# A change to a kernel

A Trainium2 kernel in Tile. Each change is traced through the code before it is run; then its result is given, and at the end why.

## The inputs

From the reference program:

~~~python
D_MODEL = 1024
BATCH = 1
SEQ = 256
DEPTH = 2
GRID_W = 64
CTX_LEN = 256
HEAD_DIM = 64
AXIS_DIM = HEAD_DIM // 2
ROPE_THETA = 10000.0
A_HEADS = 6
A_KV = 2
A_GROUP = A_HEADS // A_KV
C_HEADS = 6
C_KV = 2
C_GROUP = C_HEADS // C_KV
POOL_GROUPS = 4
POOL_CH = 64
POOL_WIDTH = POOL_GROUPS * POOL_CH
POOL_WINDOWS = (2, 4, 8, 16)
WINDOW = 128
Q_BLOCK = 128
BAND = Q_BLOCK + 2 * WINDOW
D_FF = 4 * D_MODEL
N_BRANCH = 3
A_QW = A_HEADS * HEAD_DIM
A_KVW = A_KV * HEAD_DIM
C_QW = C_HEADS * HEAD_DIM
C_KVW = C_KV * HEAD_DIM
IN_SPLITS = (A_QW, A_KVW, A_KVW, C_QW, C_KVW, C_KVW, POOL_WIDTH, D_MODEL, D_MODEL, D_MODEL)
IN_WIDTH = A_QW + 2 * A_KVW + C_QW + 2 * C_KVW + POOL_WIDTH + N_BRANCH * D_MODEL
EPS = 1e-6
NEG = -1e30
kernel_name = "hybrid_prefix_gqa_pool_window_block"
_drawn_inputs = setup_inputs
def setup_inputs(seed: int = 0) -> dict:
    key = jax.random.key(seed)
    ks = jax.random.split(key, 24)
    f32 = jnp.float32
    nrm = lambda k, shp, s: jax.random.normal(k, shp, f32) * s
    return {
        "x": nrm(ks[0], (BATCH, SEQ, D_MODEL), 1.0),
        "c": nrm(ks[1], (BATCH, D_MODEL), 1.0),
        "ctx": nrm(ks[2], (BATCH, CTX_LEN, D_MODEL), 1.0),
        "c_ctx": nrm(ks[3], (D_MODEL,), 1.0),
        "w_ada": nrm(ks[4], (DEPTH, D_MODEL, 6 * D_MODEL), 0.5 * D_MODEL ** -0.5),
        "b_ada": nrm(ks[5], (DEPTH, 6 * D_MODEL), 0.02),
        "norm1": 1.0 + nrm(ks[6], (DEPTH, D_MODEL), 0.1),
        "norm2": 1.0 + nrm(ks[7], (DEPTH, D_MODEL), 0.1),
        "w_in": nrm(ks[8], (DEPTH, D_MODEL, IN_WIDTH), D_MODEL ** -0.5),
        "q_norm_a": 1.0 + nrm(ks[9], (DEPTH, HEAD_DIM), 0.1),
        "k_norm_a": 1.0 + nrm(ks[10], (DEPTH, HEAD_DIM), 0.1),
        "q_norm_c": 1.0 + nrm(ks[11], (DEPTH, HEAD_DIM), 0.1),
        "k_norm_c": 1.0 + nrm(ks[12], (DEPTH, HEAD_DIM), 0.1),
        "sink_c": nrm(ks[13], (DEPTH, C_HEADS), 0.5),
        "w_pool": nrm(ks[14], (DEPTH, POOL_GROUPS, POOL_CH, POOL_CH), POOL_CH ** -0.5),
        "pool_scale": 1.0 + nrm(ks[15], (DEPTH, POOL_WIDTH), 0.1),
        "w_br_a": nrm(ks[16], (DEPTH, A_QW, D_MODEL), A_QW ** -0.5),
        "w_br_b": nrm(ks[17], (DEPTH, POOL_WIDTH, D_MODEL), POOL_WIDTH ** -0.5),
        "w_br_c": nrm(ks[18], (DEPTH, C_QW, D_MODEL), C_QW ** -0.5),
        "w_out": nrm(ks[19], (DEPTH, D_MODEL, D_MODEL), D_MODEL ** -0.5),
        "w_mlp1": nrm(ks[20], (DEPTH, D_MODEL, D_FF), D_MODEL ** -0.5),
        "w_mlp2": nrm(ks[21], (DEPTH, D_FF, D_MODEL), D_FF ** -0.5),
    }
def setup_inputs(seed=0):
    import zlib
    import numpy as np
    out = dict(_drawn_inputs(seed))
    spreads = {}
    factors = {'ctx': 3.212,
     'q_norm_a': 8.0,
     'k_norm_a': 8.0,
     'q_norm_c': 8.0,
     'k_norm_c': 8.0,
     'sink_c': 8.0,
     'pool_scale': 2.729}
    for name, (base, spread) in spreads.items():
        noise = np.random.default_rng([zlib.crc32(name.encode()), seed]).standard_normal(out[name].shape)
        drawn = base * np.exp(spread * noise) if base else spread * noise
        out[name] = __import__('jax').numpy.asarray(drawn.astype(out[name].dtype))
    for name, factor in factors.items():
        out[name] = (out[name] * factor).astype(out[name].dtype)
    return out
~~~

## The kernel

This version passes the check below. Parts that the changes do not touch are left out, as marked.

~~~python
from contextlib import ExitStack
import concourse.bass as bass
import concourse.tile as tile
from concourse import mybir
from concourse.masks import make_identity
from concourse._compat import with_exitstack
F32 = mybir.dt.float32
F32R = mybir.dt.float32r
AF = mybir.ActivationFunctionType
ALU = mybir.AluOpType
AX = mybir.AxisListType
PSUM = bass.MemoryType.PSUM
P = 128
D = 1024
KD = D // P
DEPTH = 2
NLAT, NCTX = 256, 256
HD = 64
NH, NKV, NG = 6, 2, 3
DFF = 4096
EPS = 1e-6
SCALE = HD ** -0.5
NEG = -1e30
POOL_WINDOWS = (2, 4, 8, 16)
W_STAGE_BUFS = 3
W_HL_BUFS = 4
B_BUFS = 70
ATT_LANES = 3
ADA_PAUSE = 0.3
STA_BUFS = 2
ADA_SLACK = 5.0
QK_SLACK = 2.0
ATT_SLACK = 0.5
PV_SLACK = 0.3
CHUNKS = (
# ... lines 36 to 39 left out
    def __init__(self):
        self.t = None
class _Engine:
    IN = ("in_", "in0", "in1", "scalar", "scalar1", "scalar2", "scale", "bias")
    def __init__(self, flow, eng, fixed, per):
        self._f, self._e, self._fixed, self._per = flow, eng, fixed, per
        self._gaps, self._end = [], 0.0
    def _place(self, at, cost):
        for i, (a, b) in enumerate(self._gaps):
            start = max(a, at)
            if start + cost <= b:
                self._gaps[i : i + 1] = [g for g in ((a, start), (start + cost, b)) if g[1] - g[0] > 0.05]
                return start
        start = max(self._end, at)
        if start - self._end > 0.05:
            self._gaps = [g for g in self._gaps if g[1] > self._f.now - 20] + [(self._end, start)]
        self._end = start + cost
        return start
# ... lines 58 to 85 left out
    def __init__(self, flow, eng):
        self._f, self._e = flow, eng
    def _step(self, out, lhsT, rhs, cost):
        f = self._f
        f.now = max(f.now, f.ready(lhsT, rhs)) + cost
        f.wrote(out, f.now + 0.2)
        f.used(f.now, lhsT, rhs)
    def matmul(self, out, lhsT, rhs, start, stop):
        size = 1
        for d in out.shape[1:]:
            size *= d
        self._step(out, lhsT, rhs, max(0.108, size / 2400))
        t = self._f.now
        got = self._e.matmul(out, lhsT, rhs, start=start, stop=stop)
        self._f.log.append((got, t))
        return got
    def transpose(self, out, in_, identity):
        self._step(out, in_, identity, 0.108)
        return self._e.transpose(out, in_, identity)
class _Flow:
    POW = 70.0
    def __init__(self):
        self.made = []
        self.log = []
        self.now = 0.0
        self.dma = 0.0
        self.threads = []
        self.count = 0
        self.times = {}
        self.uses = {}
        self.rings = {}
    @staticmethod
    def _blocks(ap):
        dims = [tuple(d) for d in ap.ap]
        c0 = ap.offset % dims[0][0] if dims[0][0] else 0
        c1 = c0 + sum((n - 1) * abs(st) for st, n in dims[1:])
        n = ap.tensor.name
        return [(n, b) for b in range(c0 // 128, c1 // 128 + 1)]
    def ready(self, *aps):
        return max([self.times.get(b, 0.0) for ap in aps for b in self._blocks(ap)], default=0.0)
    def wrote(self, ap, t):
        for b in self._blocks(ap):
            self.times[b] = max(t, self.times.get(b, 0.0))
    def used(self, t, *aps):
        for ap in aps:
            n = ap.tensor.name
            self.uses[n] = max(t, self.uses.get(n, 0.0))
    def ring(self, key, bufs, ap):
        r = self.rings.setdefault(key, [])
        if len(r) >= bufs:
            t = self.uses.get(r[-bufs], 0.0) + 0.1
            for b in self._blocks(ap):
                self.times[b] = t
        r.append(ap.tensor.name)
    def loaded(self, ap, nbytes):
        self.dma = max(self.dma, self.ready(ap) - 1.5) + nbytes / 360e3 + 0.05
        self.wrote(ap, self.dma + 1.9)
    def set(self, ev, *aps):
        ev.t = max(self.ready(*aps), 0.0) if aps else self.now
    def spawn(self, gen, prio):
        self.count += 1
        self.threads.append([prio, self.count, gen, self.now])
    def run(self):
        while self.threads:
            best, soon = None, None
            for th in self.threads:
                at = th[3].t if isinstance(th[3], _Event) else th[3]
                if at is None:
                    continue
                if at <= self.now:
                    if best is None or th[:2] < best[:2]:
                        best = th
                elif soon is None or at < soon:
                    soon = at
            if best is None:
                assert soon is not None, "threads wait for each other"
                self.now = soon
                continue
            try:
                got = next(best[2])
            except StopIteration:
                self.threads.remove(best)
                continue
            best[3] = self.now if got is None else got
P_NORM, P_ATT, P_SIDE, P_ADA, P_MAIN = 0, 1, 2, 4, 5
@with_exitstack
def kernel_body(ctx: ExitStack, tc: tile.TileContext, a: dict, out: bass.AP):
    nc = tc.nc
    fl = _Flow()
    V = _Engine(fl, nc.vector, 0.07, 1.04e-3)
    S = _Engine(fl, nc.scalar, 0.1, 0.83e-3)
    G = _Engine(fl, nc.gpsimd, 0.2, 2.2e-3)
    PE = _TensorEngine(fl, nc.tensor)
    cp = ctx.enter_context(tc.tile_pool(name="cp", bufs=1))
    wp = ctx.enter_context(tc.tile_pool(name="wp", bufs=W_STAGE_BUFS))
    bp = ctx.enter_context(tc.tile_pool(name="bp", bufs=B_BUFS))
    sp = ctx.enter_context(tc.tile_pool(name="sp", bufs=8))
    pp = ctx.enter_context(tc.tile_pool(name="pp", bufs=8, space=PSUM))
    uid = [0]
    def nm(s):
        uid[0] += 1
        return f"{s}_{uid[0]}"
    def big(dt=F32, s="b"):
        t = bp.tile([P, 512], dt, tag="b", name=nm(s))
        fl.made.append((fl.now, t.tensor.name))
        return t
    tmp = big
    def small(w, s="s", bufs=8):
        return sp.tile([P, w], F32, tag=s, name=nm(s), bufs=bufs)
    def bank(s="ps"):
        return pp.tile([P, 512], F32, tag="ps", name=nm(s))
    def const(shape, dt, s):
        return cp.tile(shape, dt, tag=s, name=s)
    def load(dst, src):
        size = 4
        for d in dst.shape:
            size *= d
        fl.loaded(dst, size) if dst.space == bass.MemoryType.SB else None
        nc.sync.dma_start(out=dst, in_=src)
    class Stream:
        def __init__(self):
            self.todo, self.staged, self.ready = [], [], []
        def plan(self, src, nk, ncol):
            self.todo.append((src, nk, ncol))
        def _stage(self):
            if self.todo and len(self.staged) < 2:
                src, nk, ncol = self.todo.pop(0)
                st = wp.tile([P, 2048], F32, tag="st", name=nm("st"))
                fl.ring("st", W_STAGE_BUFS, st)
                v = st[:, : nk * ncol].rearrange("p (k n) -> p k n", k=nk)
                load(v, src)
                self.staged.append((v, nk, ncol))
                return True
            return False
        def _split(self):
# ... lines 221 to 223 left out
            res = []
            step = max(1, 1024 // ncol)
            for k0 in range(0, nk, step):
                kk = min(step, nk - k0)
                hi = wp.tile([P, 1024], F32R, tag="wh", name=nm("wh"), bufs=W_HL_BUFS)
                lo = wp.tile([P, 1024], F32R, tag="wl", name=nm("wl"), bufs=W_HL_BUFS)
# ... lines 230 to 238 left out
        def next(self):
            if not self.ready:
                self._split()
            res = self.ready.pop(0)
            if not self.ready and (self.staged or self.todo):
                self._split()
            while self._stage():
                pass
            return res
    ws = Stream()
    def use(chunk):
        return fl.ready(*chunk[0])
    def split_keep(src, nk, ncol, res, ev):
        st = wp.tile([P, 2048], F32, tag="st", name=nm("st"))
        fl.ring("st", W_STAGE_BUFS, st)
        v = st[:, : nk * ncol].rearrange("p (k n) -> p k n", k=nk)
        load(v, src)
        yield fl.ready(v)
        for c in range(0, ncol, 512):
            row = []
            for k in range(nk):
                hi, lo = big(F32R, "kh"), big(F32R, "kl")
                yield from hilo_steps(v[:, k, c : c + 512], hi, lo)
                row.append((hi, lo))
            res.append(row)
        fl.set(ev, *[q for row in res for p in row for q in p])
    def mm3(ps, lh, rh, start, stop):
        PE.matmul(ps, lh[0], rh[0], start=start, stop=False)
        PE.matmul(ps, lh[0], rh[1], start=False, stop=False)
        PE.matmul(ps, lh[1], rh[0], start=False, stop=stop)
    def hilo(src, hi, lo):
        S.copy(out=hi, in_=src)
        V.tensor_tensor(out=lo, in0=src, in1=hi.bitcast(F32), op=ALU.subtract)
    def hilo_steps(src, hi, lo):
        S.copy(out=hi, in_=src)
        yield fl.ready(hi)
        V.tensor_tensor(out=lo, in0=src, in1=hi.bitcast(F32), op=ALU.subtract)
    class Pair:
        def __init__(self, hi=None, lo=None):
            self.hi, self.lo, self.ev = hi, lo, _Event()
        def done(self):
            fl.set(self.ev, self.hi, self.lo)
        def cols(self, c):
            return self.hi[:, c], self.lo[:, c]
    def late(ev):
        return ev.t is None or ev.t > fl.now
    NT = 4
    x = [[None, None] for _ in range(NT)]
    x_ev = [[_Event(), _Event()] for _ in range(NT)]
    def load_x(t):
        src = a["x"][0] if t < 2 else a["ctx"][0]
        r = (t % 2) * P
        for n in range(2):
            x[t][n] = big(s="x")
            load(x[t][n], src[r : r + P, n * 512 : (n + 1) * 512])
            fl.set(x_ev[t][n], x[t][n])
    s_raw = const([P, KD, 2], F32, "s_raw")
    load(s_raw, a["cc"])
    b_col = const([P, DEPTH, 48], F32, "b_col")
    n_col = const([P, DEPTH, 2, KD], F32, "n_col")
    s_th = const([P, KD, 2], F32, "s_th")
    s_col = const([P, KD, 2], F32, "s_col")
    S.activation(s_th, s_raw, AF.Tanh, scale=0.5)
    V.scalar_tensor_tensor(out=s_col, in0=s_th, scalar=1.0, in1=s_raw, op0=ALU.add, op1=ALU.mult)
    V.tensor_scalar(out=s_col, in0=s_col, scalar1=0.5, scalar2=None, op0=ALU.mult)
    s4 = const([P, KD, 4], F32R, "s4")
    hilo(s_col, s4[:, :, 0:2], s4[:, :, 2:4])
    s2 = const([P, KD, 4], F32, "s2")
    G.memset(s2, 0.0)
    V.tensor_copy(out=s2[:, :, 0:2], in_=s_col)
    ident = const([P, P], F32, "ident")
    make_identity(nc, ident)
    neg_half = const([P, 4], F32, "neg_half")
    G.memset(neg_half, -0.5)
    mods, AB, ab_ev = {}, {}, {}
    for l in range(DEPTH):
        mods[l] = const([P, 4, 2, KD], F32, f"mod{l}")
        for which in range(2):
            for v in range(2 if (l, which) != (DEPTH - 1, 1) else 1):
                AB[l, which, v] = (const([P, KD], F32, f"A{l}{which}{v}"), mods[l][:, 2 * which, v])
                ab_ev[l, which, v] = [_Event(), _Event()]
    def finish_mod(l, which, vec, half):
        m = mods[l]
        c = slice(half * 4, half * 4 + 4)
        V.scalar_tensor_tensor(out=AB[l, which, vec][0][:, c], in0=m[:, 2 * which + 1, vec, c], scalar=1.0, in1=n_col[:, l, which, c], op0=ALU.add, op1=ALU.mult)
        fl.set(ab_ev[l, which, vec][half], AB[l, which, vec][0][:, c])
    first_w = {}
    def load_first(j):
        first_w[j] = []
        for kk in range(KD):
            t = big(s="w0")
            load(t, a["wada"][0, j, kk // 4, :, kk % 4])
            first_w[j].append(t)
    def ada_first(half):
        l = 0
        for typ in range(2):
            j = 2 * typ + half
            ps = bank("ada")
            for kk in range(KD):
                w = first_w[j][kk]
                yield fl.ready(w)
                if kk % 2 == 0:
                    PE.matmul(ps[:4], s2[:, kk], w, start=(kk == 0), stop=False)
                else:
                    hi, lo = big(F32R, "wh0"), big(F32R, "wl0")
                    yield from hilo_steps(w, hi, lo)
                    yield fl.ready(hi, lo)
                    PE.matmul(ps[:4], s4[:, kk], hi, start=False, stop=False)
                    PE.matmul(ps[:4], s4[:, kk], lo, start=False, stop=(kk == KD - 1))
            yield fl.ready(ps[:4])
            row = tmp(s="arow")
            S.copy(out=row[:4], in_=ps[:4])
            yield fl.ready(row[:4])
            pt = bank("adat")
            for i in range(4):
                PE.transpose(pt[:, i * 4 : i * 4 + 4], row[:4, i * P : (i + 1) * P], ident[:4, :4])
            yield fl.ready(pt[:, :16])
            ev = small(16, "adaev", 2)
            V.tensor_copy(out=ev, in_=pt[:, :16])
            e3 = ev.rearrange("p (i v) -> p v i", v=4)
            dst = mods[l][:, typ, :, half * 4 : half * 4 + 4]
            V.tensor_tensor(out=dst, in0=e3[:, 0:2], in1=e3[:, 2:4], op=ALU.add)
            bc = b_col[:, l, typ * 8 + half * 4 : typ * 8 + half * 4 + 4].unsqueeze(1).to_broadcast([P, 2, 4])
            V.tensor_tensor(out=dst, in0=dst, in1=bc, op=ALU.add)
        for v in range(2):
            finish_mod(l, 0, v, half)
    def ada_acc(l, j, vecs, accs):
        def fetch(h):
            st = wp.tile([P, 2, 512], F32, tag="sta", name=nm("sta"), bufs=STA_BUFS)
            fl.ring("sta", STA_BUFS, st)
            load(st, a["wada"][l, j, h // 2, :, 2 * (h % 2) : 2 * (h % 2) + 2])
            return st
        nxt = fetch(0)
        for h in range(4):
            st = nxt
            if h < 3:
                nxt = fetch(h + 1)
# ... lines 376 to 378 left out
            for k in range(2):
                kk = 2 * h + k
                for acc, vec in zip(accs, vecs):
                    sc = s_col[:, kk, vec : vec + 1]
                    if kk == 0:
                        V.tensor_scalar(out=acc, in0=st[:, k], scalar1=sc, scalar2=None, op0=ALU.mult)
                    else:
                        V.scalar_tensor_tensor(out=acc, in0=st[:, k], scalar=sc, in1=acc, op0=ALU.mult, op1=ALU.add)
                yield fl.ready(*accs) + ADA_PAUSE
    def ada_cols(l, which, vecs):
        for half in range(2):
            for typ in range(2):
                idx = 3 * which + typ
                accs = []
                yield from ada_acc(l, idx * 2 + half, vecs, accs)
                yield fl.now + ADA_SLACK
                for acc, vec in zip(accs, vecs):
                    pt = bank("act")
                    for i in range(4):
                        PE.transpose(pt[:, i * P : (i + 1) * P], acc[:, i * P : (i + 1) * P], ident)
                    dst = mods[l][:, 2 * which + typ, vec, half * 4 : half * 4 + 4]
                    V.tensor_reduce(out=dst, in_=pt.rearrange("p (i q) -> p i q", i=4), axis=AX.X, op=ALU.add)
                    c0 = idx * 8 + half * 4
                    V.tensor_tensor(out=dst, in0=dst, in1=b_col[:, l, c0 : c0 + 4], op=ALU.add)
            for v in vecs:
                finish_mod(l, which, v, half)
    rows, rows_ev = {}, {}
    for l in range(DEPTH):
        for i in (2, 5):
            rows[l, i] = [[None, None], [None, None]]
            rows_ev[l, i] = _Event()
    def ada_rows(l, idx, vecs, ones, factor):
        for half in range(2):
            accs = []
            yield from ada_acc(l, idx * 2 + half, vecs, accs)
            hl = []
            for acc in accs:
                ah, al = tmp(F32R, "ach"), tmp(F32R, "acl")
                hilo(acc, ah, al)
                hl.append((ah, al))
            yield fl.ready(*[q for p in hl for q in p]) + ADA_SLACK
            for (ah, al), vec in zip(hl, vecs):
                ps = bank("ar")
                PE.matmul(ps, ones, ah, start=True, stop=False)
                PE.matmul(ps, ones, al, start=False, stop=True)
                g = big(s="grow")
                c0 = idx * D + half * 512
                load(g, a["b_ada"][l : l + 1, c0 : c0 + 512].to_broadcast([P, 512]))
                V.scalar_tensor_tensor(out=g, in0=g, scalar=factor, in1=ps, op0=ALU.mult, op1=ALU.add)
                rows[l, idx][vec][half] = g
        fl.set(rows_ev[l, idx], *[g for r in rows[l, idx] for g in r if g is not None])
    for t in range(NT):
        load_x(t)
    load(b_col, a["bcol"])
    load(n_col, a["ncol"])
    load_first(0)
    load_first(2)
    identr = const([P, P], F32R, "identr")
    S.copy(out=identr, in_=ident)
    ones = {}
    for f in (0.5, 1.0):
        of = tmp(s="ones")
        G.memset(of[:, :P], f)
        ones[f] = const([P, P], F32R, f"ones{f}")
        S.copy(out=ones[f], in_=of[:, :P])
    rope = const([P, 2, 2, HD], F32, "rope")
    gains = const([P, DEPTH, 4, HD], F32, "gains")
    negsink = const([P, DEPTH, NH], F32, "negsink")
    sink = const([P, DEPTH, NH], F32, "sink")
    mask = const([P, 2, P], F32R, "mask")
    icnt = const([P, 2, NLAT], F32, "icnt")
    pscale = const([P, DEPTH, 2], F32, "pscale")
    def constants():
        load(rope, a["rope"])
        load(gains, a["gains"].to_broadcast([P, DEPTH, 4, HD]))
        load(sink, a["sink"].to_broadcast([P, DEPTH, NH]))
        V.tensor_scalar(out=negsink, in0=sink, scalar1=-1.0, scalar2=None, op0=ALU.mult)
        mst = tmp(s="mst")
        load(mst[:, : 2 * P], a["mask"])
        S.copy(out=mask, in_=mst[:, : 2 * P].rearrange("p (b k) -> p b k", b=2))
        load(icnt, a["icnt"])
        load(pscale, a["pscale"])
    def rms_scale(ss, n, width):
        V.tensor_scalar(out=ss, in0=ss, scalar1=1.0 / width, scalar2=EPS, op0=ALU.mult, op1=ALU.add)
        yield fl.ready(ss)
        G.tensor_tensor(out=ss, in0=ss, in1=neg_half[:, :n], op=ALU.pow)
    class Normed:
        def __init__(self):
            self.t = [(big(F32R, "hh"), big(F32R, "hl")) for _ in range(KD)]
            self.ev = [[_Event() for _ in range(KD)] for _ in range(2)]
        def __getitem__(self, k):
            return self.t[k]
    def norm_tile(t, xh):
# ... lines 472 to 481 left out
        for n in range(2):
            h = tmp(s="xh")
            V.tensor_scalar(out=h, in0=x[t][n], scalar1=r, scalar2=None, op0=ALU.mult)
            xh[n] = h
        fl.set(xh[2], *xh[:2])
    def norm(l, which, stream, hT, early=False):
        xh = [[None, None, _Event()] for _ in range(2)]
        for i in range(2):
            fl.spawn(norm_tile(2 * stream + i, xh[i]), P_NORM)
        if not early:
            yield ab_ev[l, which, stream][1]
        for i in range(2):
            yield xh[i][2]
        for k2 in range(0, KD, 2):
            ps = bank("xT")
            for kk in range(2):
                k = k2 + kk
                for i in range(2):
                    c = (k % 4) * P
                    PE.transpose(ps[:, kk * 256 + i * P : kk * 256 + (i + 1) * P], xh[i][k // 4][:, c : c + P], ident)
            fl.spawn(mod_out(l, which, hT, stream, k2, ps, early), P_NORM)
            yield
    def mod_out(l, which, hT, stream, k2, ps, early):
        A, B = AB[l, which, stream]
# ... lines 506 to 508 left out
        if early:
            src = big(s="xT")
            V.tensor_copy(out=src, in_=ps)
            yield ab_ev[l, which, stream][k2 // 4]
        ts_ = []
        for kk in range(2):
            k = k2 + kk
            v = src[:, kk * 256 : (kk + 1) * 256]
            S.activation(hT[k][0][:, cols], v, AF.Identity, scale=A[:, k : k + 1], bias=B[:, k : k + 1])
            t = tmp(s="h32")
            V.tensor_scalar(out=t[:, :256], in0=v, scalar1=A[:, k : k + 1], scalar2=B[:, k : k + 1], op0=ALU.mult, op1=ALU.add)
            ts_.append(t)
        for kk in range(2):
            hi, lo = hT[k2 + kk]
            yield fl.ready(hi[:, cols], ts_[kk][:, :256])
            V.tensor_tensor(out=lo[:, cols], in0=ts_[kk][:, :256], in1=hi[:, cols].bitcast(F32), op=ALU.subtract)
            fl.set(hT.ev[stream][k2 + kk], hi[:, cols], lo[:, cols])
    QA, KA, QC, KC = 0, 1, 2, 3
    def plan_layer(l):
        last = l == DEPTH - 1
        for c in CHUNKS[l]:
            ws.plan(a["win"][l, c], KD, 256)
        for n in range(2):
            for kh in range(2):
                ws.plan(a["wout"][l, n, kh], 4, 512)
        nblk = 1 if last else 2
        nc1 = 16 // nblk
        ng = 8 // nblk
        for blk in range(nblk):
            for c in range(nc1):
                ws.plan(a["w1"][l, blk * nc1 + c], KD, 256)
            for n in range(2):
                for _ in range(2 if (blk == nblk - 1 and n == 1 and not last) else 1):
                    for g in range(ng):
                        ws.plan(a["w2"][l, n, blk * ng + g], 4, 512)
    def layer(l, hT, hT_next):
        last = l == DEPTH - 1
        NQ = NLAT if last else NLAT + NCTX
        q_tiles = range(2 if last else 4)
        streams = range(1 if last else 2)
        tabs = []
        for kind in range(4):
            tb = cp.tile([P, 2, 2, HD], F32, tag=f"tab{kind}", name=f"tab{kind}_{l}")
            gb = gains[:, l, kind].unsqueeze(1).unsqueeze(1).to_broadcast([P, 2, 2, HD])
            G.tensor_tensor(out=tb, in0=rope, in1=gb, op=ALU.mult)
            tabs.append(tb)
        qst, kkt, vt, evs = {}, {}, {}, {}
        for br in "AC":
            for h in range(NH):
                evs["q", br, h] = _Event()
            for h in range(NKV):
                evs["k", br, h] = _Event()
            evs["o", br] = _Event()
        evs["o", "B"] = _Event()
        att = {"A": [None] * 3, "B": [None] * 2, "C": [None] * 3}
        def qk_norm(ps, c0, nh, kind, t, hi, lo, ev):
            w = nh * HD
            src = ps[:, c0 : c0 + w]
            yield fl.ready(src)
            sq = tmp(s="sq")
            S.activation(sq[:, :w], src, AF.Square)
            r = small(4, "qr", 12)
            rv = r[:, :nh]
            yield fl.ready(sq[:, :w])
            V.tensor_reduce(out=rv, in_=sq[:, :w].rearrange("p (h d) -> p h d", h=nh), axis=AX.X, op=ALU.add)
            yield fl.ready(rv)
            yield from rms_scale(rv, nh, HD)
            yield fl.ready(rv)
            z = tmp(s="z")
            zv = z[:, :w].rearrange("p (h d) -> p h d", h=nh)
            V.tensor_tensor(out=zv, in0=src.rearrange("p (h d) -> p h d", h=nh), in1=rv.unsqueeze(2).to_broadcast([P, nh, HD]), op=ALU.mult)
            yield fl.ready(z[:, :w])
            y = tmp(s="y")
            yv = y[:, :w].rearrange("p (h d) -> p h d", h=nh)
            if t >= 2:
                V.tensor_tensor(out=yv, in0=zv, in1=gains[:, l, kind].unsqueeze(1).to_broadcast([P, nh, HD]), op=ALU.mult)
            else:
                y2 = y[:, :w].rearrange("p (h d e) -> p h d e", h=nh, e=2)
                ms = []
                for e in range(2):
                    m = tmp(s="m")
                    mv = m[:, :w].rearrange("p (h d) -> p h d", h=nh)
                    V.tensor_tensor(out=mv, in0=zv, in1=tabs[kind][:, e, t].unsqueeze(1).to_broadcast([P, nh, HD]), op=ALU.mult)
                    ms.append(m)
                for e in range(2):
                    m2 = ms[e][:, :w].rearrange("p (h d e) -> p h d e", h=nh, e=2)
                    V.tensor_tensor(out=y2[:, :, :, e], in0=m2[:, :, :, 0], in1=m2[:, :, :, 1], op=ALU.add)
            yield fl.ready(y[:, :w])
            if len(hi.shape) == 4:
                yv = yv.unsqueeze(2).to_broadcast([P, nh, 2, HD])
            S.copy(out=hi.bitcast(F32R), in_=yv)
            yield fl.ready(hi)
            V.tensor_tensor(out=lo, in0=yv, in1=hi, op=ALU.subtract)
            fl.set(ev, lo)
        def proj(tiles, w, first=False):
            banks = {}
# ... lines 605 to 618 left out
        def proj_kv(br, first=False):
            w = ws.next()
            yield use(w)
            kind = KA if br == "A" else KC
            v = big(F32R, "v0"), big(F32R, "v1")
            vt[br] = [q.rearrange("p (t f) -> p t f", t=4) for q in v]
            sts, wait = [], []
            def split_v(ps, t):
                yield fl.ready(ps[:, P:256])
                for h in range(NKV):
                    yield from hilo_steps(ps[:, P + h * HD : P + (h + 1) * HD], vt[br][h][:, t, :HD], vt[br][h][:, t, HD:])
            for got in proj(range(4), w, first):
                if not isinstance(got, tuple):
# ... lines 632 to 635 left out
                sts.append(st)
                wait.append(_Event())
                fl.spawn(qk_norm(ps, 0, NKV, kind, t, st[:, :, 0], st[:, :, 1], wait[-1]), P_SIDE)
                fl.spawn(split_v(ps, t), P_SIDE)
                yield
            def finish():
                for ev in wait:
                    yield ev
                yield fl.now + QK_SLACK
                for h in range(NKV):
                    pair = []
                    for hl in range(2):
                        pt = bank("kT")
                        for t in range(4):
                            PE.transpose(pt[:, t * P : (t + 1) * P], sts[t][:, h, hl].rearrange("p e d -> p (e d)"), ident)
                        kk = big(F32R, "kk")
                        S.copy(out=kk, in_=pt)
                        pair.append(kk)
                        yield
                    kkt[br, h] = pair
                    fl.set(evs["k", br, h], *pair)
            fl.spawn(finish(), P_SIDE)
        def proj_q(segs):
            w = ws.next()
            yield use(w)
            sts, wait = [], []
            for got in proj(q_tiles, w):
# ... lines 663 to 667 left out
                sts.append(st)
                for c0, nh, kind, br, h0 in segs:
                    s = st[:, c0 // HD : c0 // HD + nh]
                    wait.append(_Event())
                    fl.spawn(qk_norm(ps, c0, nh, kind, t, s[:, :, 0], s[:, :, 1], wait[-1]), P_SIDE)
                yield
            def finish():
                for ev in wait:
                    yield ev
                yield fl.now + QK_SLACK
                for c0, nh, kind, br, h0 in segs:
                    for i in range(nh):
                        pt = bank("qT")
                        for t in q_tiles:
                            PE.transpose(pt[:, t * P : (t + 1) * P], sts[t][:, c0 // HD + i].rearrange("p e d -> p (e d)"), ident)
                        q = big(F32R, "q")
                        S.copy(out=q[:, :NQ], in_=pt[:, :NQ])
                        qst[br, h0 + i] = q
                        fl.set(evs["q", br, h0 + i], q[:, :NQ])
                        yield
            fl.spawn(finish(), P_SIDE)
        running = [0]
        parts = {}
        def attend_unit(br, h, s):
# ... lines 692 to 714 left out
            if lat:
                for i in range(2):
                    yield fl.ready(sc_[i])
                    V.tensor_reduce(out=mx[:, i : i + 1], in_=sc_[i], axis=AX.X, op=ALU.max)
            else:
                yield fl.ready(sc_bank)
                V.tensor_reduce(out=mx, in_=sc_bank.rearrange("p (i k) -> p i k", i=2), axis=AX.X, op=ALU.max)
            yield fl.ready(mx)
            neg = small(2, "neg")
            den = small(2, "den")
            if br == "C":
                V.tensor_scalar(out=neg, in0=mx, scalar1=-SCALE, scalar2=negsink[:, l, h : h + 1], op0=ALU.mult, op1=ALU.min)
                yield fl.ready(neg)
                es = small(2, "es")
                V.tensor_scalar(out=es, in0=neg, scalar1=sink[:, l, h : h + 1], scalar2=None, op0=ALU.add)
            else:
                V.tensor_scalar(out=neg, in0=mx, scalar1=-SCALE, scalar2=None, op0=ALU.mult)
                yield fl.ready(neg)
            ps_ = []
# ... lines 734 to 762 left out
            for b in range(nb):
# ... lines 764 to 771 left out
                PE.matmul(po[:, :256], vs, pl[:, c], start=False, stop=(b == nb - 1))
            fl.spawn(attend_end(br, h, s, po), P_ATT)
        def attend_end(br, h, s, po):
            pr = h // 2
# ... lines 776 to 779 left out
            half = tmp(s="oh")
            r = (h % 2) * HD
            cols = slice(s * 256, s * 256 + 256)
            S.copy(out=half[:HD, :256], in_=po[HD:, :256])
            yield fl.ready(half[:HD, :256])
            V.tensor_tensor(out=o32[r : r + HD, cols], in0=po[:HD, :256], in1=half[:HD, :256], op=ALU.add)
            yield fl.ready(o32[:, cols])
            parts[br, pr][1] += 1
            if parts[br, pr][1] == 2 * len(streams):
                oh, ol = big(F32R, "oh"), big(F32R, "ol")
                yield from hilo_steps(o32[:, :NQ], oh[:, :NQ], ol[:, :NQ])
                att[br][pr] = (oh, ol)
                if all(q is not None for q in att[br]):
                    fl.set(evs["o", br], *[q[:, :NQ] for p in att[br] for q in p])
        def attend_lane(br, units):
            for h, s in units:
                yield from attend_unit(br, h, s)
        def attend(br):
            units = [(h, s) for h in range(NH) for s in streams]
            for i in range(ATT_LANES):
                fl.spawn(attend_lane(br, units[i::ATT_LANES]), P_ATT)
        def pool():
# ... lines 802 to 828 left out
            def mix(m, ps):
# ... lines 830 to 832 left out
                for s in streams:
                    wait.append(_Event())
                    fl.spawn(mix_stream(m, ps, s, pt, wait[-1]), P_SIDE)
                for ev in wait:
                    yield ev
# ... lines 838 to 852 left out
            for m in range(2):
                ps = bank("u")
                for k in range(KD):
                    wk = tuple(q[:, m * P : (m + 1) * P] for q in w[k])
                    mm3(ps[:, :NQ], wk, tuple(q[:, :NQ] for q in hT[k]), k == 0, k == KD - 1)
                    yield
                fl.spawn(mix(m, ps), P_SIDE)
        y = [None] * KD
        ys = []
        def branch(br, first, final):
# ... lines 863 to 865 left out
            def br_weights(q):
                if br == "B":
                    q = 0
                if q in wb:
                    return
                wb[q] = ([], _Event())
                if br == "B":
                    src, nk, ncol = a["wbr_b"][l], 2, 1024
                    wb[1] = wb[0]
                else:
                    src, nk, ncol = a["wbr_" + br.lower()][l, q], 3, 512
                fl.spawn(split_keep(src, nk, ncol, *wb[q]), P_SIDE)
            def project(m, th):
                br_weights(m // 4)
# ... lines 880 to 891 left out
                if final:
                    ys.append(Pair())
                fl.spawn(gated(m, th, pb), P_SIDE)
            def tanh(th, pg):
                yield fl.ready(pg[:, :NQ])
                th[0] = tmp(s="th")
                S.activation(th[0][:, :NQ], pg[:, :NQ], AF.Tanh, scale=0.5)
            def gated(m, th, pb):
                th = th[0]
                yield fl.ready(pb[:, :NQ], th[:, :NQ])
                if first:
                    y[m] = big(s="y")
                    V.scalar_tensor_tensor(out=y[m][:, :NQ], in0=th[:, :NQ], scalar=1.0, in1=pb[:, :NQ], op0=ALU.add, op1=ALU.mult)
                    return
                V.scalar_tensor_tensor(out=th[:, :NQ], in0=th[:, :NQ], scalar=1.0, in1=pb[:, :NQ], op0=ALU.add, op1=ALU.mult)
                yield fl.ready(th[:, :NQ])
                V.tensor_tensor(out=y[m][:, :NQ], in0=y[m][:, :NQ], in1=th[:, :NQ], op=ALU.add)
                if final:
                    yield fl.ready(y[m][:, :NQ])
                    yp = ys[m]
                    yp.hi, yp.lo = big(F32R, "yh")[:, :NQ], big(F32R, "yl")[:, :NQ]
                    yield from hilo_steps(y[m][:, :NQ], yp.hi, yp.lo)
                    yp.done()
            for c in range(4):
# ... lines 916 to 919 left out
                for i in range(2):
# ... lines 921 to 926 left out
                    th = [None]
                    fl.spawn(tanh(th, pg), P_SIDE)
                    pend.append((m, th))
                    while len(pend) > 1 and not late(ev):
                        yield from project(*pend.pop(0))
            if ev.t is None or ev.t > fl.now:
                yield ev
            for m, th in pend:
                yield from project(m, th)
        def to_residual(ps, t, n, idx):
            yield fl.ready(ps)
            yield rows_ev[l, idx]
            tm = tmp(s="res")
            V.tensor_tensor(out=tm, in0=rows[l, idx][t // 2][n], in1=ps, op=ALU.mult)
            yield fl.ready(tm)
            V.tensor_tensor(out=x[t][n], in0=x[t][n], in1=tm, op=ALU.add)
            fl.set(x_ev[t][n], x[t][n])
        def token_major(src, nch, n, groups, idx, again):
            ch = []
            for gi, g in enumerate(groups):
# ... lines 947 to 961 left out
                for t in g:
                    fl.spawn(to_residual(acc[t], t, n, idx), P_NORM)
        tg = [[0, 1], [2, 3]][: len(streams)]
        if l == 0:
# ... lines 966 to 990 left out
        for s in streams:
            fl.spawn(norm(l, 1, s, h2), P_NORM)
        for n in range(2):
            if last:
# ... lines 995 to 1000 left out
        for blk in range(nblk):
            at = []
            def relu2(ps):
                if last:
                    j = len(at) % 2
                    if j == 0:
                        relu2.pair = big(F32R, "ah"), big(F32R, "al")
                    at.append(Pair(*(q[:, j * 256 : j * 256 + 256] for q in relu2.pair)))
                else:
                    at.append(Pair())
                fl.spawn(relu2_steps(ps, at[-1]), P_SIDE)
            def relu2_steps(ps, p):
                yield fl.ready(ps[:, :NQ])
# ... lines 1014 to 1016 left out
                if p.hi is None:
                    p.hi, p.lo = big(F32R, "ah"), big(F32R, "al")
                S.activation(p.hi, r[:, :NQ], AF.Square)
                sq = tmp(s="sq32")
                V.tensor_tensor(out=sq[:, :NQ], in0=r[:, :NQ], in1=r[:, :NQ], op=ALU.mult)
                yield fl.ready(p.hi, sq[:, :NQ])
                V.tensor_tensor(out=p.lo, in0=sq[:, :NQ], in1=p.hi.bitcast(F32), op=ALU.subtract)
                p.done()
            def hidden(w, i, ps, cols, s=None):
                for k in range(KD):
                    for e in h2.ev[: len(streams)] if s is None else [h2.ev[s]]:
                        if late(e[k]):
                            yield e[k]
                    wk = tuple(q[:, i * P : (i + 1) * P] for q in w[k])
                    mm3(ps[:, cols], wk, tuple(q[:, cols] for q in h2[k]), k == 0, k == KD - 1)
                    yield
# ... lines 1033 to 1045 left out
                    for i in range(2):
                        yield from hidden(w2_[j], i, banks[2 * j + i], slice(256, 512), 1)
                        relu2(banks[2 * j + i])
                c = 2
            while c < nc1:
                w = ws.next()
                yield use(w)
                for i in range(2):
                    ps = bank("h1")
                    yield from hidden(w, i, ps, slice(0, NQ))
                    relu2(ps)
                c += 1
            fin = blk == nblk - 1
            if fin:
                for t in q_tiles:
                    for n in range(2):
                        x_ev[t][n].t = None
                if not last:
                    for s in range(2):
                        fl.spawn(norm(l + 1, 0, s, hT_next()), P_NORM)
            for n in range(2):
                split_groups = fin and n == 1 and not last
                yield from token_major(at, ng, n, tg if split_groups else [list(q_tiles)], 5, split_groups)
        for t in q_tiles:
            for n in range(2):
                yield x_ev[t][n]
    def ada_all():
        yield layer_started[0]
        yield from ada_rows(0, 2, (0, 1), ones[0.5], 0.5)
        yield from ada_cols(0, 1, (0, 1))
        yield from ada_rows(0, 5, (0, 1), ones[1.0], 1.0)
        yield from ada_cols(1, 0, (0, 1))
        yield from ada_cols(1, 1, (0,))
        yield from ada_rows(1, 2, (0,), ones[0.5], 0.5)
        yield from ada_rows(1, 5, (0,), ones[1.0], 1.0)
    layer_started = [_Event()]
    def main():
        nxt = []
        def hT_next():
            if not nxt:
                nxt.append(Normed())
            return nxt[0]
        yield from layer(0, h0, hT_next)
        yield from layer(1, nxt[0], None)
        for t in range(2):
            for n in range(2):
                load(out[0, t * P : (t + 1) * P, n * 512 : (n + 1) * 512], x[t][n])
    h0 = Normed()
    def start():
        for s in range(2):
            fl.spawn(norm(0, 0, s, h0, early=True), P_NORM)
        plan_layer(0)
        plan_layer(1)
        ws._stage()
        fl.spawn(ada_first(0), P_SIDE)
        for j in (1, 3):
            load_first(j)
        constants()
        fl.spawn(ada_first(1), P_SIDE)
        fl.set(layer_started[0])
        yield from main()
    fl.spawn(start(), P_MAIN)
    fl.spawn(ada_all(), P_ADA)
    fl.run()
    global FLOW
    FLOW = fl
def _layout(inp):
    import numpy as np
    f = np.float32
    A = {k: np.asarray(v) for k, v in inp.items()}
    r = {"x": A["x"], "ctx": A["ctx"], "b_ada": A["b_ada"]}
    r["cc"] = np.stack([A["c"][0], A["c_ctx"]], -1).reshape(KD, P, 2).transpose(1, 0, 2)
    r["bcol"] = A["b_ada"].reshape(DEPTH, 48, P).transpose(2, 0, 1)
    r["ncol"] = np.stack([A["norm1"], A["norm2"]], 1).reshape(DEPTH, 2, KD, P).transpose(3, 0, 1, 2)
    r["wada"] = A["w_ada"].reshape(DEPTH, 2, 4, P, 12, 512).transpose(0, 4, 1, 3, 2, 5)
    blocks = [3, 4, 0, 1, 2, 5, 8, 9, 6, 7] + list(range(10, 36))
    w = A["w_in"].reshape(DEPTH, KD, P, 36, P)[:, :, :, blocks]
    r["win"] = w.reshape(DEPTH, KD, P, 18, 256).transpose(0, 3, 2, 1, 4)
    r["gains"] = np.stack([A["q_norm_a"], A["k_norm_a"], A["q_norm_c"], A["k_norm_c"]], 1)[None]
    r["sink"] = A["sink_c"][None]
    wpl = np.zeros((DEPTH, P, 2, P), f)
    for g in range(4):
        m, o = g // 2, (g % 2) * HD
        wpl[:, o : o + HD, m, o : o + HD] = A["w_pool"][:, g]
    r["wpool"] = wpl
    r["pscale"] = A["pool_scale"].reshape(DEPTH, 2, P).transpose(2, 0, 1)
    for b in "ac":
        r["wbr_" + b] = A["w_br_" + b].reshape(DEPTH, 3, P, 2, 512).transpose(0, 3, 2, 1, 4)
    r["wbr_b"] = A["w_br_b"].reshape(DEPTH, 2, P, D).transpose(0, 2, 1, 3)
    r["wout"] = A["w_out"].reshape(DEPTH, 2, 4, P, 2, 512).transpose(0, 4, 1, 3, 2, 5)
    r["w1"] = A["w_mlp1"].reshape(DEPTH, KD, P, 16, 256).transpose(0, 3, 2, 1, 4)
    r["w2"] = A["w_mlp2"].reshape(DEPTH, 8, 4, P, 2, 512).transpose(0, 4, 1, 3, 2, 5)
    tok = np.arange(NLAT)
    inv = (f(1.0) / (f(10000.0) ** (np.arange(0, 32, 2, dtype=f) / f(32)))).astype(f)
    ang = np.concatenate([(tok // 64).astype(f)[:, None] * inv, (tok % 64).astype(f)[:, None] * inv], -1)
    cos, sin = np.cos(ang).astype(f), np.sin(ang).astype(f)
    t0 = np.stack([cos, -sin], -1).reshape(2, P, HD)
    t1 = np.stack([sin, cos], -1).reshape(2, P, HD)
    r["rope"] = np.stack([t0, t1], 0).transpose(2, 0, 1, 3)
    i, j = np.arange(P)[:, None], np.arange(P)[None, :]
    big = f(NEG / SCALE)
    r["mask"] = np.stack([np.where(j <= i, f(0), big), np.where(j >= i, f(0), big)], 1)
    cnt = np.stack([np.minimum(tok + w - w // 2, NLAT) - np.maximum(tok - w // 2, 0) for w in POOL_WINDOWS])
    ic = (f(1.0) / cnt.astype(f)).astype(f).reshape(2, 2, NLAT)
    r["icnt"] = np.repeat(ic, HD, axis=1).transpose(1, 0, 2)
    return {k: np.ascontiguousarray(v, dtype=f) for k, v in r.items()}
def kernel(**inputs):
# ... lines 1153 to 1157 left out
    for name, v in lay.items():
        arrays[f"in_{name}_dram"] = v
        args[name] = nc.dram_tensor(f"in_{name}_dram", v.shape, F32, kind="ExternalInput").ap()
    out = nc.dram_tensor("out_0_dram", (1, NLAT, D), F32, kind="ExternalOutput").ap()
    with tile.TileContext(nc) as tc:
        kernel_body(tc, args, out)
    r = _run(nc, [arrays], core_ids=[0])
    return r.results[0]["out_0_dram"]
~~~

## The check

Each version is built for the chip and then run in the instruction-level simulator with its race detector on. The run must end, and the outputs must be finite and agree with the reference within bounds. A version can fail by a data race, a semaphore race, a deadlock, NaN or inf, wrong values, a read of memory that it has not written, or a refusal by the build. The simulator fills memory that was never written with NaN and refuses most reads of bytes that still belong to an earlier tile. Tile gives a tile its slot at its first write; tiles of one tag take their slots in the order in which the code first writes them, while other ready work may be reordered; a deadlock over slots is found when the kernel is built.

## Change 1, to the kernel above

~~~diff
--- before.py
+++ after.py
@@ -322,21 +322,23 @@
         c = slice(half * 4, half * 4 + 4)
         V.scalar_tensor_tensor(out=AB[l, which, vec][0][:, c], in0=m[:, 2 * which + 1, vec, c], scalar=1.0, in1=n_col[:, l, which, c], op0=ALU.add, op1=ALU.mult)
         fl.set(ab_ev[l, which, vec][half], AB[l, which, vec][0][:, c])
-    first_w = {}
-    def load_first(j):
-        first_w[j] = []
-        for kk in range(KD):
-            t = big(s="w0")
-            load(t, a["wada"][0, j, kk // 4, :, kk % 4])
-            first_w[j].append(t)
+    first_w = {(j, kk): _Event() for j in range(4) for kk in range(KD)}
+    def load_first(js):
+        for j in js:
+            for kk in range(KD):
+                t = big(s="w0")
+                load(t, a["wada"][0, j, kk // 4, :, kk % 4])
+                fl.set(first_w[j, kk], t)
+                first_w[j, kk].tile = t
+                yield max(fl.dma - 4, fl.now)
     def ada_first(half):
         l = 0
         for typ in range(2):
             j = 2 * typ + half
             ps = bank("ada")
             for kk in range(KD):
-                w = first_w[j][kk]
-                yield fl.ready(w)
+                yield first_w[j, kk]
+                w = first_w[j, kk].tile
                 if kk % 2 == 0:
                     PE.matmul(ps[:4], s2[:, kk], w, start=(kk == 0), stop=False)
                 else:
@@ -431,8 +433,6 @@
         load_x(t)
     load(b_col, a["bcol"])
     load(n_col, a["ncol"])
-    load_first(0)
-    load_first(2)
     identr = const([P, P], F32R, "identr")
     S.copy(out=identr, in_=ident)
     ones = {}
@@ -1096,15 +1096,15 @@
             fl.spawn(norm(0, 0, s, h0, early=True), P_NORM)
         plan_layer(0)
         plan_layer(1)
+        fl.spawn(ada_first(0), P_SIDE)
+        fl.spawn(ada_first(1), P_SIDE)
+        yield from load_first((0, 2))
         ws._stage()
-        fl.spawn(ada_first(0), P_SIDE)
-        for j in (1, 3):
-            load_first(j)
+        fl.spawn(main(), P_MAIN)
+        yield from load_first((1, 3))
         constants()
-        fl.spawn(ada_first(1), P_SIDE)
         fl.set(layer_started[0])
-        yield from main()
-    fl.spawn(start(), P_MAIN)
+    fl.spawn(start(), P_NORM)
     fl.spawn(ada_all(), P_ADA)
     fl.run()
     global FLOW
~~~

### Trace

1. The diff, hunk by hunk.
 - Hunk 1: `first_w` becomes a dict of 32 `_Event` objects. `load_first(js)` becomes a generator that makes `big(s="w0")` tiles (tag "b", 70 slots), sets an event and `.tile`, and yields `max(fl.dma - 4, fl.now)` per tile.
 - Hunk 1, second part: `ada_first` waits on the event and takes `w` from it. The PSUM tile `ps` (tag "ps", 8 banks) is unchanged.
 - Hunk 2: the loads for j = 0 and 2 leave the setup section.
 - Hunk 3: `start` spawns both `ada_first` threads first, loads (0, 2), stages, spawns `main()`, loads (1, 3), calls `constants()`, then sets `layer_started[0]`. The constant tiles `rope`, `gains`, `sink`, `negsink`, `mask`, `icnt` and `pscale` are touched through `constants()`.
 - Hunk 3, second part: `start` is spawned at `P_NORM` (0) instead of `P_MAIN` (5).

2. Who writes `first_w[j, kk].tile` before it is read? `ada_first` does `yield first_w[j, kk]`. In `run`, an event whose `t` is None gives `at is None` and `continue`, so the thread sleeps. In `load_first` the order is `load(t, ...)`, `fl.set(...)`, `.tile = t`, then the yield. No other thread runs between the set and the attribute, because threads switch only at yields. Trips: j=0, kk=0 is set first; kk=7 is eighth; j=2 follows, which is what `ada_first(0)` needs for typ=1 (j = 2*1+0). `ada_first(1)` uses j=1 and j=3, loaded later. The class header of `_Event` lies in left-out lines; the printed constructor only sets `t`, and nothing printed forbids another attribute.

3. Does the matmul sequence still form a group? kk=0 has `start=(kk == 0)`, kk=7 is odd and ends with `stop=(kk == KD - 1)`. For kk=1 to 6 both flags are false. Each `ps` from `bank("ada")` is its own one-bank tile. Both `ada_first` threads can hold a group at once, but in different banks, and the Trainium skill's PSUM page places the clearing effect of a first matmul within one bank and the quadrants written. Accumulation is intact.

4. Can the 70 slots of tag "b" lock? `first_w` now keeps all 32 tiles referenced from Python, but the former lists did too. Before `main`, the tiles are 8 of x, 16 of `h0`, 16 of w0, plus temporaries. The x and `h0` tiles live longer; w0 tiles end at their last read by PE or by `hilo_steps`. The order of first writes changes, but the readers of w0 tiles depend only on s2, s4 and w0. The full later sum cannot be formed, since several threads have left-out parts. No cycle shows in printed lines.

5. Does `ws._stage()` work at its new place? `plan_layer(0)` and `plan_layer(1)` stand before it, so `todo` is filled. It makes one "st" tile out of 3. It runs before `main` can call `ws.next()`. This closes.

6. Is `ada_all` safe with the late `layer_started`? It yields `layer_started[0]` first, and the event is set after `constants()`. The event is set once `start` finishes its loads, so `ada_all` is delayed, not blocked. Meanwhile `main` waits on `rows_ev` and `ab_ev` in `to_residual` and `norm`, which are events with None until set; `start` does not depend on `main`, so there is no cycle there.

7. When does `main` first run relative to `constants()`? The old text called `constants()` before `yield from main()`, in one stretch. The new text is:
 `fl.spawn(main(), P_MAIN)`
 `yield from load_first((1, 3))`
 `constants()`
 `spawn` stores `self.now` as the wake time, so `main` is runnable at once, at priority 5. `start` has priority 0 and would win every tie. The question is whether `start` ever sleeps in `load_first((1, 3))`.

8. Numbers for `fl.dma`. Setup loads: `s_raw` 8192 B gives 0.073; 8 x tiles of 262144 B give 8 * 0.778 = 6.225; `b_col` 49152 B gives 0.187; `n_col` 16384 B gives 0.096. The sum is about 6.58. The first w0 load makes 7.36 and yields 3.36, while `now` is near 0. Each further load adds 0.778, so each yield lies in the future unless PE work has run past it. After the sixteenth, dma is about 19.03 and `start` resumes near now = 15.03.

9. Then `_stage` loads 128 * 2048 * 4 = 1048576 B, adding 2.963: dma is 21.99. `main` is spawned at about 15.03. Load (1, 0) makes 22.77 and yields 18.77. So `start` sleeps for about 3.7 units. Counting only `start`'s own loads, a middle trip (eighth) yields near 24.2, and the last yields near 30.4; only after that does `constants()` run.

10. Could other threads fill the whole time to 30.4 so that `main` never gets a turn? `now` advances in `_step` by 0.108 to 0.213 per PE instruction, or when no thread is ready. `norm` has 8 transposes per stream for each i, 32 in all, about 3.5 units, and its x tiles arrive near 8. `ada_first` has 1 or 2 matmuls per w0 tile, at most 0.43 against an arrival spacing of 0.778, and it sleeps on each event. `ada_all` sleeps. The ready set below priority 5 therefore empties well before 30.4, and `best` becomes `main`. The left-out parts of `norm_tile` and `mod_out` cannot wait for `constants()`, since no event tells of it.

11. What does `main` do in its first turn? It enters `layer(0, h0, hT_next)`. Before any yield the layer runs, for kind 0 to 3:
 `gb = gains[:, l, kind]...`
 `G.tensor_tensor(out=tb, in0=rope, in1=gb, op=ALU.mult)`
 Does anything write `rope` or `gains` earlier under those names? They are made by `const(...)`, which only calls `cp.tile`. The only writers are `load(rope, a["rope"])` and `load(gains, ...)`, both inside `constants()`, still some loads away. The `_Flow` model does not hold the reader back either: `ready` gives 0.0 for blocks never written, and no event guards these tiles.

12. Could the dependency tracking repair it? A read-after-write edge needs a write that precedes the read in the traced order. Here the Pool instruction is traced first and the DMA second, which makes the DMA wait for the reader. `rope` has received no first write, hence no slot, when it is read. All four `tabs` builds of layer 0 are affected.

13. Remaining places. `qk_norm` reads `gains` for t >= 2, and the branch C code reads `negsink` and `sink`; these may come before or after `constants()`, but the `tabs` reads come first. `mask`, `icnt` and `pscale` have readers in left-out lines or later.

14. Weighing. The event handshake, the PSUM groups and the staging close. The read of `rope` and `gains` ahead of their only writers follows from the schedule's arithmetic, with a margin of about 15 time units, so it is met on every run. Depending on where it is caught, it could surface as NaN from unwritten bytes, but the direct form is a read of memory that nothing has written. The forecast is a failure by such a read.

Verdict before the run: it reads memory that it has not written, or goes out of bounds (chance of passing: 4 in 100).

### Result

The version read memory that it had not written, or went out of bounds.

~~~text
RuntimeError: Attempt to read data for sbuf tensor rope_129 (id: 37) accessed memory that's uninitialized
~~~

## Trying a fix

Steps 7 to 11 found this: `rope_129` (id 37) is the tile `rope` that `gb`'s neighbour, the `tabs` multiply, reads. The repair traces `constants()` before `main` becomes runnable; moving that call alone also covers `gains` and keeps the loads for j = 1 and 3 paced.

~~~diff
--- before.py
+++ after.py
@@ -1101,7 +1101,7 @@
         yield from load_first((0, 2))
         ws._stage()
+        constants()
         fl.spawn(main(), P_MAIN)
         yield from load_first((1, 3))
-        constants()
         fl.set(layer_started[0])
     fl.spawn(start(), P_NORM)
~~~

`constants()` contains no yield, so every constant is written in the trace before `main` is spawned, and Tile can order the readers behind the loads. The new order puts `mst` ahead of the last 16 w0 tiles in tag "b" and moves six loads forward. At most 70 slots and 8 banks remain the limits; a lock over them, or a slip in left-out lines that the first fault hid, is the remaining risk, and looks small. Chance of passing: 88 in 100.

The patched version passed the check.

The run confirms that emitting `constants()` before `main` is spawned closes the read. It ran in the simulator, not on a chip. The patch cures the fault: the paced loads and the early `main` remain. What it gives up is order in the load queue: six constant loads now precede those for j = 1 and 3, about 2.51 units in the flow model. No other printed place needs mending.

## Why change 1 failed

The deciding rule, from the code and borne out by the run, is that an operand's writer must be emitted before its reader: tracking orders a read behind the writes already traced and adds none.

In the passing kernel `start` reached `yield from main()` only after `constants()` had returned, and that order alone protected the four table builds.

A chip would be harmed: the multiply would take whatever bytes lay there, and the layer 0 tables would be wrong (not run).

The trace in hindsight. Step 11 decided it, resting on the sleep computed in steps 8 and 9. Recounted, the figures hold, 30.4 with only `start`'s own loads counted: 6.58, 19.03, 21.99, 18.77 and 30.4, with 32 transposes costing about 3.5.

The run does not settle "hence no slot, when it is read" in step 12: the message names an SBUF tensor whose memory is uninitialized, and does not tell when Tile placed it. The emission order in that step stands.

Step 4 is false where it says that the readers of the w0 tiles "depend only on s2, s4 and w0": at odd `kk`, `ada_first` also takes two new tiles of tag "b" for `hi` and `lo`. The patched version passed, so no lock over them arises in its order. Step 6 names the wrong waiter: `to_residual` and `norm` are spawned as threads of their own, and those threads, not `main`, do the waiting there.

Step 10 rested partly on left-out lines of `norm_tile` and `mod_out`; the result settles that `main` ran before `constants()`. Its "no event tells of it" is false, because `layer_started[0]` is set right after `constants()`; among the printed lines only `ada_all` waits on it. Step 13 left the readers of `mask`, `icnt` and `pscale` open. The failing run does not settle them; the patched version emits the writes of all three before `main` exists, so its pass does not show whether they would have come too early.

To carry over. When a change to a generator-driven kernel may let other threads run before a setup routine, list every tile that the routine alone writes and check that no thread can emit a read of one before its write is emitted, be it through an event set after the write or through the order of calls and spawns.
